# A change to a kernel

A Trainium2 kernel in raw Bass. Each change is traced through the code before it is run; then its result is given, and at the end why.

## The inputs

From the reference program:

~~~python
D_MODEL = 1024
BATCH = 1
SEQ = 512
DEPTH = 2
N_MIXERS = 2
GRID_W = 64
N_MEM = 256
MEM_HEADS = 4
MEM_DH = 64
MEM_W = MEM_HEADS * MEM_DH
NA_HEADS = 12
NA_DH = 64
NA_W = NA_HEADS * NA_DH
WIN_H_MAX = 8
WIN_W = 16
ML_HEADS = 4
ML_DH = 192
ML_W = ML_HEADS * ML_DH
CONV_K = 5
CHUNK = 128
MIX_W = NA_W + MEM_W
N_EXPERTS = 16
N_GROUPS = 4
EXPERTS_PER_GROUP = N_EXPERTS // N_GROUPS
TOP_K = 2
D_EXPERT = 512
MOE_BLOCK = 128
ALPHA = (2 * DEPTH) ** 0.25
BETA = (8 * DEPTH) ** -0.25
LN_EPS = 1e-5
DEPTH_2 = 1
MLA_HEADS = 8
MLA_Q_RANK = 384
MLA_KV_RANK = 256
MLA_NOPE_DIM = 128
MLA_ROPE_DIM = 64
MLA_V_DIM = D_MODEL // MLA_HEADS
ROPE_THETA = 10000.0
Q_BLOCK = 128
DIL_GROUPS = ((128, 1), (512, 4), (2048, 16))
DIL_HEADS = 8
DIL_HEAD_DIM = D_MODEL // DIL_HEADS
N_DIL_HEADS = len(DIL_GROUPS) * DIL_HEADS
REL_BUCKETS = 32
REL_MAX_DIST = 1024
EC_CAPACITY_FACTOR = 2
D_FF_EXPERT = 2 * D_MODEL
N_BRANCHES = 2
NORM_EPS = 1e-6
NEG_INF = -1e30
D_IN = sum(SPLIT_SIZES)
def setup_inputs(seed=0):
    out = dict(first_inputs(seed))
    for name, value in second_inputs(seed + 1).items():
        if name != "x":
            out[name + "_2"] = value
    return out
def setup_inputs(seed=0):
    import zlib
    import numpy as np
    out = dict(_drawn_inputs(seed))
    spreads = {}
    factors = {'mem_ln_g': 5.458,
     'mem_ln_b': 3.253,
     'na_rpb': 5.494,
     'ml_norm_g': 2.85,
     'ml_skip': 4.491,
     'b_ada_2': 4.335,
     'g_norm_mix_2': 8.0,
     'g_q_lat_2': 8.0,
     'g_kv_lat_2': 8.0,
     'w_uq_2': 3.076,
     'rel_bias_2': 3.039,
     'g_norm_ffn_2': 7.894,
     'g_final_2': 2.785}
    for name, (base, spread) in spreads.items():
        noise = np.random.default_rng([zlib.crc32(name.encode()), seed]).standard_normal(out[name].shape)
        drawn = base * np.exp(spread * noise) if base else spread * noise
        out[name] = jnp.asarray(drawn.astype(out[name].dtype))
    for name, factor in factors.items():
        out[name] = (out[name] * factor).astype(out[name].dtype)
    return out
~~~

## The kernel

This version passes the check below. Parts that the changes do not touch are left out, as marked.

~~~python
import math
from contextlib import ExitStack, contextmanager
import numpy as np
import concourse.bass as bass
from concourse import mybir
F32 = mybir.dt.float32
I32 = mybir.dt.int32
U32 = mybir.dt.uint32
ALU = mybir.AluOpType
ACT = mybir.ActivationFunctionType
AX = mybir.AxisListType
ds = bass.ds
P = 128
S = 512
NT = S // P
D = 1024
KD = D // P
# ... lines 18 to 22 left out
GRID_W = 64
N_MEM = 256
# ... lines 25 to 28 left out
WIN_W = 16
# ... lines 30 to 35 left out
N_EXP, N_GRP, EPG = 16, 4, 4
D_EXP = 512
MOE_ROWS, MOE_BLOCKS = 96, 26
SLOT_ROWS = -(-MOE_ROWS * MOE_BLOCKS // 128) * 128
# ... lines 40 to 44 left out
CAP = 2 * S // N_EXP
D_FF = 2048
class Stage:
    def __init__(self, nc, name):
        self.nc, self.name, self.sems, self.ctx = nc, name, [], ExitStack()
    def sb(self, name, shape, dt=F32):
        return self.ctx.enter_context(self.nc.sbuf_tensor(f"{self.name}_{name}", list(shape), dt))
    def ps(self, name, shape=(P, 512)):
        return self.ctx.enter_context(self.nc.psum_tensor(f"{self.name}_{name}", list(shape), F32))
    def sem(self, name):
        s = self.nc.alloc_semaphore(f"{self.name}_{name}")
        self.sems.append(s)
        return s
@contextmanager
def stage(nc, name):
    st = Stage(nc, name)
# ... lines 61 to 90 left out
class WeightSlots:
    def __init__(self, nc, hold, name, slots, width, add):
        sb = lambda n, shape: hold.enter_context(nc.sbuf_tensor(f"{name}_{n}", shape, F32))
        self.w = [sb(f"w{r}", [P, width]) for r in range(slots)]
        self.add = [sb(f"add{r}", [1, 384]) for r in range(slots)] if add else None
        self.ready = [nc.alloc_semaphore(f"{name}_w_ready{r}") for r in range(slots)]
# ... lines 97 to 103 left out
def gemms(nc, name, jobs, side=None, order=None, slots=2, after=None, ahead=None, held=None, begun=0):
# ... lines 105 to 110 left out
    with stage(nc, name) as st:
        ws = held if held else WeightSlots(nc, st.ctx, name, slots, width, any(jb["add"] is not None for jb in jobs))
        w_of, rows_add, w_ready = ws.view, ws.add, ws.ready
# ... lines 114 to 118 left out
        stored = [st.sem(f"stored{r}") for r in range(2)]
# ... lines 120 to 126 left out
        with nc.Block() as block:
# ... lines 128 to 164 left out
                                mm = nc.tensor.transpose(bank[0:wd, u * P:(u + 1) * P], jb["rows"][:, u, lo:lo + wd],
                                                         jb["ident"][:])
# ... lines 167 to 186 left out
            def _(act):
                for n, (jb, j) in enumerate(chunks):
# ... lines 189 to 194 left out
                    for g in range(jb["G"]):
# ... lines 196 to 205 left out
                        else:
                            bank = ps[t % 8][0:jb["op"], 0:jb["ow"]]
                            row = o_of(jb, m % 2)[:, g, :] if jb["sb"] is None else jb["sb"](j, g)
                            if jb["tok"]:
                                bank, row = jb["tok"](bank, row)
# ... lines 211 to 213 left out
            def _(pool):
                for n, (jb, j) in enumerate(chunks):
# ... lines 216 to 218 left out
                    if jb["sb"] is None:
# ... lines 220 to 229 left out
                        pool.dma_start(out, src).then_inc(stored[m % 2], 16)
                    if extra:
                        extra.pool(pool, n)
                    if last and n == last["chunk"]:
                        for r in range(2):
                            if m >= r:
                                pool.wait_ge(stored[r], 16 * len(range(r, m + 1, 2)))
                        last["issue"](pool)
                for r in range(2):
                    if len(saved) > r:
                        pool.wait_ge(stored[r], 16 * len(range(r, len(saved), 2)))
# ... lines 241 to 243 left out
            def _(dve):
                if extra:
                    extra.vector(dve)
def prologue(nc, a, x, xT, memT, condT, ident, strict, ones, iota, pidx, weights):
    MT = N_MEM // P
    with stage(nc, "pro") as st:
        it, pi = st.sb("it", [P, P], I32), st.sb("pi", [P, 1], I32)
        m = st.sb("mem", [P, MT, D])
        rows, gb, sg = st.sb("rows", [2 * KD, P]), st.sb("gb", [P, 2 * KD]), st.sb("sg", [P, KD])
# ... lines 253 to 258 left out
        var_ready, sqrt_ready, m_ready = st.sem("var_ready"), st.sem("sqrt_ready"), st.sem("m_ready")
        x_turned, x_taken, m_turned = st.sem("x_turned"), st.sem("x_taken"), st.sem("m_turned")
        with nc.Block() as block:
            @block.sync
            def _(sp):
                for t in range(MT):
                    sp.dma_start(m[:, t, :], a["mem"][0][t * P:(t + 1) * P, :]).then_inc(m_in[t], 16)
                for t in range(NT):
                    sp.dma_start(x[:, t, :], a["x"][0][t * P:(t + 1) * P, :]).then_inc(x_in[t], 16)
                sp.dma_start(condT[:, :, 0], a["c_P"]).then_inc(c_in, 16)
                sp.dma_start(rows[0:KD, :], a["mem_ln_g"].rearrange("(k p) -> k p", p=P)).then_inc(gb_in, 16)
                sp.dma_start(rows[KD:2 * KD, :], a["mem_ln_b"].rearrange("(k p) -> k p", p=P)).then_inc(gb_in, 16)
                weights(sp)
            @block.gpsimd
            def _(pool):
                nc.gpsimd.iota(it[:], [[1, P]], base=0, channel_multiplier=0)
                nc.gpsimd.iota(pi[:], [[0, 1]], base=0, channel_multiplier=1)
                nc.gpsimd.memset(ones[:], 1.0)
                nc.gpsimd.drain().then_inc(c_ready, 1)
            @block.tensor
            def _(pe):
# ... lines 280 to 289 left out
                nc.tensor.transpose(mp[0][:, 0:2 * KD], rows[:], ident[0:2 * KD, 0:2 * KD]).then_inc(gb_turned, 1)
                pe.wait_ge(m_ready, 1)
# ... lines 292 to 298 left out
            def _(act):
                act.wait_ge(var_ready, 1)
                nc.scalar.activation(sq[:], sq[:], ACT.Sqrt).then_inc(sqrt_ready, 1)
                for n in range(2 * NT):
                    t, c0 = n // 2, n % 2 * 4
                    act.wait_ge(x_turned, n + 1)
                    nc.scalar.activation(xT[:, c0:c0 + 4, t * P:(t + 1) * P], xp[n % 4][:].rearrange("p (c t) -> p c t", t=P),
                                         ACT.Copy).then_inc(x_taken, 1)
                act.wait_ge(c_in, 16)
                nc.scalar.activation(sg[:], condT[:, :, 0], ACT.Sigmoid).then_inc(sig, 1)
            @block.vector
            def _(dve):
# ... lines 311 to 315 left out
                V.tensor_scalar(ident[:], iota[:], pidx[:, 0:1], None, ALU.is_equal).then_inc(id_ready, 1)
# ... lines 317 to 332 left out
                last.then_inc(m_ready, 1)
# ... lines 334 to 343 left out
def pair_attention(nc, name, ident, jobs, clear=None):
# ... lines 345 to 351 left out
    with stage(nc, name) as st:
# ... lines 353 to 367 left out
        with nc.Block() as block:
            @block.sync
            def _(sp):
                for m, (n, jb, p) in enumerate(loads):
                    if m >= NB:
                        sp.wait_ge(s_taken, loads[m - NB][0] + 2)
                    sp.dma_start(bias[m % NB][:], jb["bias_src"](p)).then_inc(b_in[m % NB], 16)
                    if m == NB - 1 and zero_rows:
                        sp.wait_ge(z_ready, 1)
                    if m >= NB - 1:
                        e = len(loads) - NB + 1
                        for rows in zero_rows[len(zero_rows) * (m - NB + 1) // e:len(zero_rows) * (m - NB + 2) // e]:
                            sp.dma_start(rows, z[:]).then_inc(cleared, 16)
                if zero_rows:
                    sp.wait_ge(cleared, 16 * len(zero_rows))
# ... lines 383 to 490 left out
            def _(pool):
                if zero_rows:
                    nc.gpsimd.memset(z[:], 0.0).then_inc(z_ready, 1)
                for s in range(N):
                    pool.wait_ge(rden_ready, s + 1)
                    for e in range(2):
                        v = pr[s % 3][e][:].rearrange("p (b n) -> p b n", b=2)
                        x = nc.gpsimd.tensor_tensor(v, v, rden[:, s % 4, 2 * e:2 * e + 2].unsqueeze(2).to_broadcast([P, 2, 256]),
                                                    ALU.mult)
                    x.then_inc(norm_done, 1)
# ... lines 501 to 505 left out
def closing(nc, name, x, xT, ident, norms, W=None, moe=None, alpha=1.0, gate=None, h=None, router=None, fetch=None):
    E = N_EXP
# ... lines 508 to 512 left out
    with stage(nc, name) as st:
# ... lines 514 to 519 left out
        part = [st.sb(f"part{r}", [P, 512]) for r in range(2)] if gate is not None else None
        rows = [[st.sb(f"row{n}{t}", [P, D]) for t in range(NT)] for n in range(2)] if moe else None
        idx = [st.sb(f"idx{n}", [P, NT], U32) for n in range(2)] if moe else None
# ... lines 523 to 526 left out
        idx_ready, got, scaled = st.sem("idx_ready"), [st.sem(f"got{t}") for t in range(NT)], st.sem("scaled")
# ... lines 528 to 542 left out
        with nc.Block() as block:
# ... lines 544 to 604 left out
            def _(dve):
                V = nc.vector
                def resid(t):
# ... lines 608 to 613 left out
                    for q in range(2):
                        cut = slice(q * 512, (q + 1) * 512)
                        if W is not None:
# ... lines 617 to 620 left out
                            else:
                                if t == 0 and q == 0:
                                    dve.wait_ge(vec_in, 16 * n_vec)
                                V.tensor_mul(part[q][:], o_ps[t % 2][q][:], gt[:, cut]).then_inc(bank_taken, 1)
# ... lines 625 to 666 left out
                if moe:
                    V.tensor_copy(idx[0][:], moe["posA"][:])
                    V.tensor_copy(idx[1][:], moe["posB"][:])
                    V.drain().then_inc(idx_ready, 1)
# ... lines 671 to 681 left out
            def _(act):
                def weigh(t):
                    if moe:
                        act.wait_ge(got[t], 32)
                        nc.scalar.activation(rows[0][t][:], rows[0][t][:], ACT.Copy, scale=moe["wA"][:, t:t + 1]).then_inc(scaled, 1)
# ... lines 687 to 718 left out
            def _(pool):
                if moe:
                    pool.wait_ge(idx_ready, 1)
                    for t in range(NT):
                        for n in range(2):
                            pool.indirect_dma_start(out=rows[n][t][:], out_offset=None, in_=moe["y"],
                                                    in_offset=bass.IndirectOffsetOnAxis(ap=idx[n][:, t:t + 1], axis=0)) \
# ... lines 726 to 734 left out
                        if shift[i] is not None:
                            nc.gpsimd.drain()
                            e = nc.gpsimd.tensor_tensor(y, y, shift[i][:], ALU.add)
                        e.then_inc(y_pool[i], 1)
def ln(gain, shift):
# ... lines 740 to 763 stand in the diff
            def _(sp):
                sp.dma_start(rb[:], bcast_rows(router_b)).then_inc(loaded, 16)
                for n in range(3):
                    moe_load(sp, w0, w0_ready, weights, n, 0)
# ... lines 768 to 789 stand in the diff
                for e in range(E):
# ... lines 791 to 798 stand in the diff
                dve.wait_ge(loaded, 16)
                V.drain()
                V.tensor_tensor(bi[:], sc[:], rb[:].unsqueeze(1).to_broadcast([P, NT, E]), ALU.add)
                V.drain()
                b22 = bi[:].rearrange("p t (g a b) -> p (t g) a b", a=2, b=2)
# ... lines 804 to 814 left out
                def first_max(src, ranks, out, n):
                    wide = [P, NT, n]
# ... lines 817 to 828 left out
                V.tensor_scalar(gone[:], first[:], 1.0, -NEG, ALU.subtract, ALU.mult)
                V.tensor_tensor(grp(bi[:]), grp(bi[:]), flat(first[:]).unsqueeze(2).to_broadcast([P, G, EPG]), ALU.mult)
                V.drain()
                V.tensor_tensor(grp(bi[:]), grp(bi[:]), flat(gone[:]).unsqueeze(2).to_broadcast([P, G, EPG]), ALU.add)
                V.drain()
                first_max(bi, rank_e, oh[0], E)
# ... lines 835 to 841 stand in the diff
                V.tensor_reduce(wA[:], tmp[:], AX.X, ALU.add)
                V.tensor_reduce(wB[:], eq[:], AX.X, ALU.add)
                V.drain()
                V.tensor_add(wsum[:], wA[:], wB[:])
                V.drain()
                V.reciprocal(wsum[:], wsum[:])
                V.drain()
                V.tensor_mul(wA[:], wA[:], wsum[:])
# ... lines 850 to 861 stand in the diff
                V.drain()
                V.tensor_mul(tmp[:], oh[0][:], pos[:])
                V.tensor_mul(eq[:], oh[1][:], pos[:])
                V.drain()
                V.tensor_reduce(posA[:], tmp[:], AX.X, ALU.add)
                V.tensor_reduce(posB[:], eq[:], AX.X, ALU.add)
# ... lines 868 to 874 stand in the diff
                V.tensor_reduce(bl[:], below[:], AX.X, ALU.add)
                V.drain()
                V.tensor_scalar(blk_e[:, 0:B], bl[:], float(E - 1), None, ALU.min)
                V.drain()
                V.tensor_scalar(bl[:, 0:B // 2], iota[:, 0:B // 2], 2.0, ends[:, E - 1:E], ALU.mult, ALU.is_lt)
                V.drain()
                V.tensor_reduce(nbl[:], bl[:, 0:B // 2], AX.X, ALU.add)
                V.drain()
# ... lines 883 to 889 stand in the diff
    lo, hi = slice(0, MAIN), slice(MAIN, P)
    last = MOE_BLOCKS // 2 - 1
    with stage(nc, name) as st:
        xs = [st.sb(f"xs{r}", [MB, D]) for r in range(2)]
        xs_ready = [st.sem(f"xs_ready{r}") for r in range(2)]
        xg = [st.sb(f"xg{r}", [P, KD, MB]) for r in range(2)]
# ... lines 896 to 898 left out
        yb = [st.sb(f"y{r}", [P, 512]) for r in range(2)]
        ytb = [st.sb(f"yt{r}", [P, 256]) for r in range(2)]
        x_ps, h_ps = st.ps("x_ps"), st.ps("h_ps")
        gu_ps = [st.ps(f"gu_ps{r}") for r in range(2)]
        tgu_ps = [st.ps(f"tgu_ps{r}", (P, 256)) for r in range(2)]
        y_ps, ty_ps = st.ps("y_ps"), st.ps("ty_ps", (P, 256))
        turned, xg_copied = st.sem("turned"), st.sem("xg_copied")
        main_ready, tail_ready = st.sem("main_ready"), st.sem("tail_ready")
        act_main, act_tail = st.sem("act_main"), st.sem("act_tail")
# ... lines 908 to 914 stand in the diff
            @block.sync
            def _(sp):
                def rows(b, r):
                    sp.dma_start(xs[r][:], slots_dram[ds(b * MB, MB), :]).then_inc(xs_ready[r], 16)
                def load_pair(i):
                    e = [sp.value_load(blk_e[0:1, ds(2 * i + 2 + r, 1)], min_val=0, max_val=N_EXP - 1) for r in range(2)]
                    for r in range(2):
                        sp.wait_ge(turned, 4 * i + 2 * r + 3)
                        rows(2 * i + 2 + r, r)
                        sp.wait_ge(tail_ready, 2 * i + r + 3)
                        moe_load(sp, w[r], w_ready[r], weights, 0, e[r])
                        moe_load(sp, w[r], w_ready[r], weights, 1, e[r])
                    for r in range(2):
                        sp.wait_ge(down_ready, 2 * i + r + 3)
# ... lines 929 to 942 stand in the diff
                    pe.wait_ge(xg_copied, 2 * b + h + 1)
                    for c in range(4):
                        mm = nc.tensor.transpose(x_ps[:, c * MB:(c + 1) * MB], xs[r][:, (4 * h + c) * P:(4 * h + c + 1) * P],
                                                 ident[0:MB, 0:MB])
                    mm.then_inc(turned, 1)
                def gate_up(i, r):
                    b = 2 * i + r
                    pe.wait_ge(xg_copied, 2 * b + 3)
                    for n in range(2):
                        pe.wait_ge(w_ready[r][n], 16 * i + 16)
# ... lines 953 to 980 left out
                def down(i, r):
                    b = 2 * i + r
                    pe.wait_ge(hT_ready, b + 2)
                    pe.wait_ge(w_ready[r][2], 16 * i + 16)
                    pe.wait_ge(y_copied, b + 1)
# ... lines 986 to 996 left out
                def body(i, more):
                    gate_up(i, 0)
                    turn_x(2 * i + 1, 1, i, 0)
                    gate_up_tail(i, 0)
                    turn_x(2 * i + 1, 1, i, 1)
                    gate_up(i, 1)
# ... lines 1003 to 1017 stand in the diff
            @block.vector
            def _(dve):
                V = nc.vector
                dve.sem_inc(hid_main, 2)
                dve.sem_inc(hid_tail, 2)
                dve.sem_inc(hT_ready, 1)
                n1 = pairs_less_one(dve)
# ... lines 1025 to 1047 left out
                body(n1)
            @block.scalar
            def _(act):
                act.sem_inc(xg_copied, 1)
                act.sem_inc(turned, 1)
# ... lines 1053 to 1063 stand in the diff
                    nc.scalar.activation(sig[r][:], gu_ps[r][lo, :], ACT.Sigmoid)
                    nc.scalar.activation(up[r][:], gu_ps[r][hi, :], ACT.Copy).then_inc(act_main, 1)
                def tail(i, r):
                    act.wait_ge(tail_ready, 2 * i + r + 3)
                    nc.scalar.activation(tsig[r][:], tgu_ps[r][lo, :], ACT.Sigmoid)
# ... lines 1069 to 1079 stand in the diff
                    tail(i, 0)
                    copy_x(2 * i + 1, 1, 1)
                    main(i, 1)
                    tail(i, 1)
                    if more:
                        copy_x(2 * i + 2, 0, 0)
                    rows_out(i, 0)
                    if more:
# ... lines 1088 to 1115 stand in the diff
    with nc.sbuf_tensor(f"escore{i}", [P, NT, N_EXP], F32) as escore:
        closing(nc, f"mix{i}", x, xT, ident, [ln(a["ln_g"][i, 0], a["ln_b"][i, 0])], W=a["w_out"][i], alpha=ALPHA,
                router=(a["router_w"], escore, ACT.Exp, -1.0))
# ... lines 1119 to 1126 stand in the diff
            moe=dict(posA=sbr[0], posB=sbr[1], wA=sbr[2], wB=sbr[3], y=y_dram))
def memory_pairs(memq, mk, mv, xT):
    return pjob(MEM_HEADS // 2, lambda p, u: memq[:, p, u * P:(u + 1) * P], lambda p, u, part: mk[part, p, :],
                lambda h, u, c: mv[:, c, h * MEM_DH:(h + 1) * MEM_DH],
                lambda p, hf, o: (xT[:, NA_W // P + p, hf * 256:(hf + 1) * 256], o), MEM_DH ** -0.5)
def build(nc, a, out):
    def dram(name, shape, dt=F32):
        return nc.dram_tensor(name, list(shape), dt, kind="Internal").ap()
    with ExitStack() as ctx:
        def sb(name, shape, dt=F32):
            return ctx.enter_context(nc.sbuf_tensor(name, list(shape), dt))
        x, xT = sb("x", [P, NT, D]), sb("xT", [P, KD, S])
        ident, strict, ones, iota = (sb(n, [P, P]) for n in ("ident", "strict", "ones", "iota"))
        pidx = sb("pidx", [P, 1])
        sbr = [sb(n, [P, NT]) for n in ("posA", "posB", "wA", "wB")] + [sb("blk_e", [P, MOE_BLOCKS + 1], I32)]
# ... lines 1142 to 1149 left out
        slots = y_dram = dram("slots", [SLOT_ROWS, D])
        start = [min(max(b * WIN_W - WIN_W // 2, 0), GRID_W - SPAN) for b in range(N_CB)]
        with ExitStack() as c0:
            naq, nak = (c0.enter_context(nc.sbuf_tensor(n, [P, NA_W // P, S], F32)) for n in ("naq", "nak"))
            v_na = c0.enter_context(nc.sbuf_tensor("v_na", [P, 2 * N_CB, NA_W], F32))
            with nc.sbuf_tensor("memT", [P, KD, N_MEM], F32) as memT, nc.sbuf_tensor("condT", [P, KD, 1], F32) as condT, \
# ... lines 1156 to 1172 left out
                def weights(sp):
# ... lines 1174 to 1211 left out
def mlstm_inputs(nc, a, xT, ident, ones, pidx, memq, xc, zs, q, k, v, a_tok, e_tok, negm, sel, mask):
# ... lines 1213 to 1225 left out
    with stage(nc, "ml1") as st:
# ... lines 1227 to 1234 left out
        zero = st.sb("zero", [P, P])
# ... lines 1236 to 1242 left out
        with nc.Block() as block:
            @block.sync
            def _(sp):
                sp.dma_start(wg[:], cols[:, :, 2 * ML_W:2 * ML_W + 16]).then_inc(g_in, 16)
                for n, (c0, cw_, G) in enumerate(chunks):
                    if n >= 2:
                        sp.wait_ge(ready, tile_end[n - 2] + 1)
                    sp.dma_start(w[n % 2][:, :, 0:cw_], cols[:, :, c0:c0 + cw_]).then_inc(w_in[n % 2], 16)
                    if n == 0:
                        sp.wait_ge(gb_clear, 1)
                        sp.dma_start(gb[0:NH, :], a["ml_gate_bT"]).then_inc(g_in, 16)
                        sp.dma_start(gb[32:32 + NH, :], a["ml_gate_bT"]).then_inc(g_in, 16)
                        sp.dma_start(cw[:], a["ml_conv_wT"].rearrange("(c p) k -> p c k", p=P)).then_inc(c_in, 16)
                        sp.dma_start(cb[:], a["ml_conv_b"][0].rearrange("(c p) -> p c", p=P), allow_slow_non_contiguous=True).then_inc(c_in, 16)
                    if n == 2:
                        sp.dma_start(wq[:], a["ml_w_qkv"][0].rearrange("s h d e -> s (h d) e")
                                     .rearrange("s (c p) e -> p (s c) e", p=P)).then_inc(wq_in, 16)
            @block.gpsimd
            def _(pool):
                nc.gpsimd.memset(gb[:], 0.0).then_inc(gb_clear, 1)
                nc.gpsimd.memset(gsm[:], 0.0)
                nc.gpsimd.memset(negm[:], 0.0)
                nc.gpsimd.memset(xm[:, :, 0:pad], 0.0)
                nc.gpsimd.memset(xm[:, :, pad + S:], 0.0)
                nc.gpsimd.drain().then_inc(cleared, 1)
                nc.gpsimd.memset(zero[:], 0.0)
                nc.gpsimd.memset(v[:, :, :, ML_DH:ML_DH + 1], 1.0)
                nc.gpsimd.drain()
                nc.gpsimd.affine_select(out=mask[:, 0, :], in_=zero[:], pattern=[[1, P]], compare_op=ALU.is_ge,
                                        fill=NEG, base=0, channel_multiplier=-1)
                nc.gpsimd.affine_select(out=mask[:, 1, :], in_=zero[:], pattern=[[-1, P]], compare_op=ALU.is_ge,
                                        fill=NEG, base=0, channel_multiplier=1).then_inc(mask_ready, 1)
            @block.tensor
            def _(pe):
# ... lines 1277 to 1281 left out
                bank = begin(0)
# ... lines 1283 to 1290 left out
                for m, (c0, cw_, G) in enumerate(chunks):
                    pe.wait_ge(w_in[m % 2], 16 * (m // 2 + 1))
                    for g in range(G):
                        bank = begin(n)
# ... lines 1295 to 1299 left out
                bank = begin(n)
# ... lines 1301 to 1309 left out
                for h in range(NH):
                    for t in range(NT):
                        bank = begin(n)
# ... lines 1313 to 1318 left out
                for h in range(NH):
                    pe.wait_ge(xc_ready, 1 if h < 2 else 2)
                    for s in range(2):
                        for g in range(HC):
                            bank = begin(n)
# ... lines 1324 to 1330 left out
            def _(act):
# ... lines 1332 to 1340 left out
                def z_half(g):
                    for c in range(3 * g, 3 * g + 3):
                        bank = take("z", c)
                        if c >= 2:
                            act.wait_ge(dve_done, c)
                        nc.scalar.activation(sgz[c % 2][:], bank[:], ACT.Sigmoid).then_inc(z_sig, 1)
# ... lines 1347 to 1354 left out
                bank = take("turn", 0)
                nc.scalar.activation(a_tok[:], bank[:, 0:NT * GR], ACT.Copy)
                nc.scalar.activation(e_tok[:], bank[:, NT * GR:2 * NT * GR], ACT.Exp).then_inc(act_done, 1)
# ... lines 1358 to 1419 left out
def mlstm_scan(nc, q, k, v, a_tok, e_tok, negm, sel, mask, hs):
# ... lines 1421 to 1424 left out
    with stage(nc, "scan") as st:
# ... lines 1426 to 1436 left out
        with nc.Block() as block:
            @block.tensor
            def _(pe):
# ... lines 1440 to 1444 left out
                def scores(m):
                    n, d, h, s, lo, hi = units[m]
# ... lines 1447 to 1469 left out
            def _(act):
                for m, (n, d, h, s, lo, hi) in enumerate(units):
                    if m >= 3:
                        act.wait_ge(wt_ready, m - 2)
                    if s == 0:
                        act.wait_ge(diag_ready, n + 1)
                    c0 = s * GR + d * 32 + h
                    bias, x0 = a_tok[:, c0:c0 + 1], (s - lo) * P
                    last = nc.scalar.activation(dec[m % 3][:, x0:x0 + P], diag[n % 2][:, s, :], ACT.Exp, bias=bias)
                    if d == 0 and s < NT - 1:
                        last = nc.scalar.activation(dec[m % 3][:, P:(hi - lo) * P], b_ps[n % 2][:, (s + 1) * P:S], ACT.Exp, bias=bias)
                    if d == 1 and s > 0:
                        last = nc.scalar.activation(dec[m % 3][:, 0:s * P], b_ps[n % 2][:, 0:s * P], ACT.Exp, bias=bias)
                    last.then_inc(dec_ready, 1)
            @block.vector
            def _(dve):
                V = nc.vector
                def masked(n):
# ... lines 1488 to 1490 left out
                    V.tensor_tensor(diag[n % 2][:], b_ps[n % 2][:].rearrange("p (t j) -> p t j", j=P),
                                    mask[:, combos[n][0], :].unsqueeze(1).to_broadcast([P, NT, P]), ALU.add).then_inc(diag_ready, 1)
# ... lines 1493 to 1515 left out
                for m, (n, d, h, s, lo, hi) in enumerate(units):
# ... lines 1517 to 1520 left out
                    V.tensor_mul(wt[m % 2][:, 0:(hi - lo) * P], s_ps[m % 2][:, 0:(hi - lo) * P],
                                 dec[m % 3][:, 0:(hi - lo) * P]).then_inc(wt_ready, 1)
# ... lines 1523 to 1540 left out
            def _(sp):
                sp.dma_start(ng[:], a["ml_norm_g"][0].rearrange("(c p) -> p c", p=P), allow_slow_non_contiguous=True).then_inc(ld, 16)
                sp.dma_start(sk[:], a["ml_skip"][0].rearrange("(c p) -> p c", p=P), allow_slow_non_contiguous=True).then_inc(ld, 16)
            @block.scalar
            def _(act):
                act.wait_ge(var_ready, 1)
                nc.scalar.activation(sq[:], sq[:], ACT.Sqrt).then_inc(sqrt_ready, 1)
# ... lines 1548 to 1576 left out
            def _(pe):
                pe.wait_ge(h_ready, 1)
                for c in range(NCH):
                    if c >= 4:
                        pe.wait_ge(t_free, c - 3)
                    for t in range(NT):
                        mm = nc.tensor.transpose(ps[c % 4][:, t * P:(t + 1) * P], hs[:, t, c * P:(c + 1) * P], ident[:])
                    mm.then_inc(t_ready, 1)
def mlstm_mixer(nc, a, x, xT, cst, mk, mv, memq):
    ident, strict, ones, iota, pidx = cst
    with ExitStack() as ctx:
        def sb(name, shape):
            return ctx.enter_context(nc.sbuf_tensor("ml_" + name, shape, F32))
        xc, zs = sb("xc", [P, NCH, S]), sb("zs", [P, NCH, S])
        hs = sb("hs", [P, NT, ML_W])
        with ExitStack() as inner:
            def si(name, shape):
                return inner.enter_context(nc.sbuf_tensor("mli_" + name, shape, F32))
# ... lines 1595 to 1615 left out
class RelativeBias:
    def __init__(self, nc, a, biases, groups, st, kept=None, space=None):
# ... lines 1618 to 1626 left out
        self.cnt = st.sb("cnt", [P, 1])
        self.mask = st.sb("mask", [P, n])
        given = {**self.kept, **(space or {})}
        self.acc = {g: given[g] if g in given else st.sb(f"acc{g}", [P, DIL_H, BIAS_WIDTH[g]]) for g in groups}
        self.neg = st.sb("neg", [P, FILL if 0 in groups else 4 * P])
        self.ld, self.filled = st.sem("bias_ld"), st.sem("filled")
        self.neg_ready, self.ready, self.stored = st.sem("neg_ready"), st.sem("bias_ready"), st.sem("bias_stored")
# ... lines 1634 to 1639 left out
    def fill(self, pool):
        pool.wait_ge(self.neg_ready, 1)
        for g in self.groups:
            if g == 0:
                flat = self.biases[0].rearrange("(p n) -> p n", p=P)
                for c in range(FILLS):
                    pool.dma_start(flat[:, c * FILL:(c + 1) * FILL], self.neg[:]).then_inc(self.filled, 16)
            if g == 2:
                flat = self.biases[2].rearrange("h p n -> p h n")
                for h in range(DIL_H):
                    pool.dma_start(flat[:, h, :], self.neg[:, 0:4 * P]).then_inc(self.filled, 16)
    def store(self, q, g):
        acc = self.acc[g]
        if g == 0:
            units = self.biases[0].rearrange("(h u p n) -> u p h n", h=DIL_H, u=4, p=P)
            for u in range(4):
                at = u * P - 64 - G0_START[u] + 64
                q.dma_start(units[u][:, :, at:at + BAND], acc[:, :, u * BAND:(u + 1) * BAND]).then_inc(self.stored, 16)
        else:
            blocks = self.biases[2].rearrange("h (c p) (u d i) -> c d p h u i", c=4, u=4, d=4)
            for c in range(4):
                for u in range(4):
                    q.dma_start(blocks[c, c][:, :, u, :], acc[32 * c:32 * c + 32, :, u * 32:(u + 1) * 32]) \
                        .then_inc(self.stored, 16)
        return (4, 0, 16)[g]
# ... lines 1665 to 1684 left out
        V, pk, pq, bucket, rel = self.nc.vector, self.pk, self.pq, self.bucket, self.rel
# ... lines 1686 to 1724 left out
        self.rows, self.pe, self.kp, self.gq, self.gk, self.qpe, self.kpe = rows, pe, kp, gq, gk, qpe, kpe
# ... lines 1726 to 1767 left out
        V, x, mv, sq, rs = self.nc.vector, self.rows, self.mv, self.sq, self.rs
# ... lines 1769 to 1792 left out
        V, ang, kk, cs, sn, gt, tm = self.nc.vector, self.ang, self.kk, self.cs, self.sn, self.gt, self.tm
# ... lines 1794 to 1804 left out
        for part in (TWO_PI_1, TWO_PI_2, TWO_PI_3):
# ... lines 1806 to 1844 left out
        sb = lambda n, shape: hold.enter_context(nc.sbuf_tensor("band_" + n, shape, F32))
        self.sb, self.qks, self.vs, self.mla, self.h = sb, qks, vs, mla, h
# ... lines 1847 to 1931 left out
        y_pool, y_dve, y_turned, y_copied = st.sem("y_pool"), st.sem("y_dve"), st.sem("y_turned"), st.sem("y_copied")
# ... lines 1933 to 1982 left out
                def store(g, half, n):
                    pool.wait_ge(out_done, last_of[n] + 1)
                    cut = slice(half * 4 * P, (half + 1) * 4 * P)
                    for u in range(U):
                        to = dilated_views(g)[1](ogs[g], u)
                        pool.dma_start(to[:, :, cut] if g == 2 else to[:, cut], og[g][:, u, cut]).then_inc(og_stored[g], 16)
# ... lines 1989 to 2246 left out
    E = N_EXP
    with stage(nc, "ecr") as st:
        mx, sm = st.sb("mx", [P, NT]), st.sb("sm", [P, NT])
        aT, rT, chosen, zero = (st.sb(n, [E, S]) for n in ("aT", "rT", "chosen", "zero"))
# ... lines 2251 to 2260 left out
            def _(sp):
                sp.dma_start(gt2[0][:], bcast_rows(gt2[1])).then_inc(vec_in, 16)
                sp.dma_start(gf[0][:], bcast_rows(gf[1])).then_inc(vec_in, 16)
                more(sp)
                sp.wait_ge(vec_in, 32)
            @block.gpsimd
            def _(pool):
                nc.gpsimd.memset(zero[:], 0.0).then_inc(z_ready, 1)
            @block.tensor
            def _(pe):
                pe.wait_ge(a_ready, 1)
                for t in range(NT):
                    mm = nc.tensor.transpose(tp[0:E, t * P:(t + 1) * P], aff[:, t, e_of], ident[:])
                mm.then_inc(at_ready, 1)
                pe.wait_ge(r_ready, 1)
                for t in range(NT):
                    mm = nc.tensor.transpose(rp[:, t * E:(t + 1) * E], rT[:, t * P:(t + 1) * P], ident[0:E, 0:E])
                mm.then_inc(rt_ready, 1)
            @block.scalar
            def _(act):
                act.wait_ge(x_ready, 1)
                nc.scalar.activation(aff[:, :, e_of], aff[:, :, e_of], ACT.Exp).then_inc(e_ready, 1)
                act.wait_ge(at_ready, 1)
                nc.scalar.activation(aT[:], tp[0:E, :], ACT.Copy).then_inc(at_copied, 1)
# ... lines 2285 to 2323 left out
        rows = a["w_down_2"][0][ds(e, 1)].rearrange("a (d p j) n -> p (a d) j n", d=4, p=P)
# ... lines 2325 to 2327 left out
def ec_experts(nc, a, x, h, xT, ident, iota, aff, rank, gt2, gf, out_dram, ring, ring_in):
    E, NS = N_EXP, 4
    PAIRS = E // 2
    TURNS = 2 * EC_STEPS // N_RING
    lo, hi = slice(0, CAP), slice(CAP, P)
# ... lines 2333 to 2337 left out
        xg = st.sb("xg", [P, KD, P])
# ... lines 2339 to 2342 left out
        h_ps = [st.ps(f"h{r}") for r in range(2)]
        y_ps, x_ps = st.ps("yp"), st.ps("x")
# ... lines 2345 to 2349 left out
        down_ready, y_copied = st.sem("down_ready"), st.sem("y_copied")
        comb_ready, comb_copied = st.sem("comb_ready"), st.sem("comb_copied")
        part_ready, added = st.sem("part_ready"), st.sem("added")
        d_ready, sq_ready, root_ready, out_ready, stored = (st.sem(n) for n in ("d_ready", "sq_ready", "root_ready",
                                                                                "out_ready", "stored"))
# ... lines 2355 to 2556 left out
                def copy_x(i, hh):
                    act.wait_ge(gath_ready, 2 * i + hh + 1)
                    nc.scalar.activation(xg[:, hh * 4:hh * 4 + 4, :].rearrange("p c s -> p (c s)"), x_ps[:],
                                         ACT.Copy).then_inc(xg_copied, 1)
# ... lines 2561 to 2585 left out
def second_block(nc, a, x, xT, cst, mod, biases, out, dram, slots, y_dram, sbr):
    ident, strict, ones, iota, pidx = cst
    sh1, sc1, gt1, sh2, sc2, gt2 = (mod[0, n * D:(n + 1) * D] for n in range(6))
    win = a["w_in_2"][0]
    with nc.sbuf_tensor("h", [P, NT, D], F32) as h, ExitStack() as held:
# ... lines 2591 to 2603 left out
        rows = hf[:, 0:NT * n_lat].rearrange("p (t f) -> p t f", t=NT)
# ... lines 2605 to 2639 left out
        sb = lambda n, s_: held.enter_context(nc.sbuf_tensor("ec_" + n, s_, F32))
# ... lines 2641 to 2661 left out
    lo = np.clip(q_cols - WIN_W // 2, 0, GRID_W - WIN_W)[:, :, None]
# ... lines 2663 to 2720 left out
~~~

## The check

Each version is built for the chip and then run in the instruction-level simulator with its race detector on. The run must end, and the outputs must be finite and agree with the reference within bounds. A version can fail by a data race, a semaphore race, a deadlock, NaN or inf, wrong values, a read of memory that it has not written, or a refusal by the build. The simulator fills memory that was never written with NaN and refuses most reads of bytes that still belong to an earlier tile.

## Change 1, to the kernel above

~~~diff
--- before.py
+++ after.py
@@ -740,24 +740,25 @@
     return dict(kind="ln", eps=LN_EPS, gain=gain, shift=shift, one_plus=None)
 def rms(gain, shift, one_plus):
     return dict(kind="rms", eps=EPS2, gain=gain, shift=shift, one_plus=one_plus)
-def route(nc, name, x, escore, router_b, sbr, strict, ones, iota, weights, w0, w0_ready, slots_dram):
+def route(nc, name, escore, router_b, sbr, idx, oneh, strict, ones, iota, weights, w0, w0_ready):
     posA, posB, wA, wB, blk_e = sbr
     with stage(nc, name) as st:
         E, G, B = N_EXP, NT * N_GRP, MOE_BLOCKS
         rb, rank_e = st.sb("rb", [P, E]), st.sb("rank_e", [P, NT, E])
         rank_g = st.sb("rank_g", [P, NT, N_GRP])
         loaded, m_ready, cum_ready = st.sem("loaded"), st.sem("m_ready"), st.sem("cum_ready")
-        idx_ready, put = st.sem("idx_ready"), st.sem("put")
         cm = st.ps("cm")
         sc, bi, tmp, eq, pos, both = (st.sb(n, [P, NT, E]) for n in ("sc", "bi", "tmp", "eq", "pos", "both"))
         oh = [st.sb(f"oh{n}", [P, NT, E]) for n in range(2)]
         hi2, lo2 = st.sb("hi2", [P, G, 2]), st.sb("lo2", [P, G, 2])
         one, two, gs, first, gone = (st.sb(n, [P, NT, N_GRP]) for n in ("one", "two", "gs", "first", "gone"))
         g1, wsum = st.sb("g1", [P, NT]), st.sb("wsum", [P, NT])
-        nb, ends, starts, zero = (st.sb(n, [P, E]) for n in ("nb", "ends", "starts", "zero"))
+        nb, ends, starts = (st.sb(n, [P, E]) for n in ("nb", "ends", "starts"))
+        Q = S // MOE_ROWS
+        acc, thr, over = st.sb("acc", [P, NT + 1, E]), st.sb("thr", [P, Q]), st.sb("over", [P, E, Q])
+        at_b = st.sb("at_b", [P, NT, MOE_ROWS])
         below = st.sb("below", [P, B, E])
         bl, nbl = st.sb("bl", [P, B]), st.sb("nbl", [P, 1])
-        idx = [st.sb(f"idx{n}", [P, NT], U32) for n in range(2)]
         flat = lambda v: v.rearrange("p t e -> p (t e)")
         with nc.Block() as block:
             @block.sync
@@ -768,22 +769,9 @@
             @block.tensor
             def _(pe):
                 pe.wait_ge(m_ready, 1)
-                for t in range(NT):
-                    mm = nc.tensor.matmul(cm[:, NT * E:(NT + 1) * E], ones[:], both[:, t, :], start=(t == 0), stop=(t == NT - 1))
-                for t in range(NT):
-                    for a in range(t):
-                        nc.tensor.matmul(cm[:, t * E:(t + 1) * E], ones[:], both[:, a, :], start=(a == 0), stop=False)
-                    mm = nc.tensor.matmul(cm[:, t * E:(t + 1) * E], strict[:], both[:, t, :], start=(t == 0), stop=True)
-                mm.then_inc(cum_ready, 1)
-            @block.gpsimd
-            def _(pool):
-                pool.wait_ge(idx_ready, 1)
-                for t in range(NT):
-                    for n in range(2):
-                        pool.indirect_dma_start(out=slots_dram, in_=x[:, t, :], in_offset=None,
-                                                out_offset=bass.IndirectOffsetOnAxis(ap=idx[n][:, t:t + 1], axis=0)) \
-                            .then_inc(put, 16)
-                pool.wait_ge(put, 16 * 2 * NT)
+                nc.tensor.matmul(cm[:, 0:NT * E], strict[:], flat(both[:]), start=True, stop=False)
+                nc.tensor.matmul(cm[:, 0:NT * E], ones[:], flat(acc[:, 0:NT, :]), start=False, stop=True)
+                nc.tensor.matmul(cm[:, NT * E:(NT + 1) * E], ones[:], acc[:, NT, :], start=True, stop=True).then_inc(cum_ready, 1)
             @block.vector
             def _(dve):
                 V = nc.vector
@@ -791,8 +779,8 @@
                     V.memset(rank_e[:, :, e:e + 1], float(E - e))
                 for g in range(N_GRP):
                     V.memset(rank_g[:, :, g:g + 1], float(N_GRP - g))
-                V.memset(zero[:], 0.0)
-                V.memset(nb[:], 1.0)
+                V.memset(acc[:, 0, :], 0.0)
+                V.tensor_scalar(thr[:], iota[:, 1:Q + 1], float(MOE_ROWS), None, ALU.mult)
                 V.tensor_scalar(tmp[:], escore[:], 1.0, None, ALU.add)
                 V.drain()
                 V.reciprocal(sc[:], tmp[:])
@@ -835,7 +823,15 @@
                 V.scalar_tensor_tensor(bi[:], oh[0][:], -1e38, bi[:], ALU.mult, ALU.add)
                 V.drain()
                 first_max(bi, rank_e, oh[1], E)
-                V.tensor_add(both[:], oh[0][:], oh[1][:]).then_inc(m_ready, 1)
+                V.tensor_add(both[:], oh[0][:], oh[1][:])
+                V.drain()
+                V.tensor_copy(acc[:, 1, :], both[:, 0, :])
+                V.tensor_add(acc[:, 2, :], both[:, 0, :], both[:, 1, :])
+                V.tensor_add(starts[:], both[:, 2, :], both[:, 3, :])
+                V.drain()
+                V.tensor_add(acc[:, 3, :], acc[:, 2, :], both[:, 2, :])
+                V.tensor_add(acc[:, 4, :], acc[:, 2, :], starts[:])
+                V.drain().then_inc(m_ready, 1)
                 V.tensor_mul(tmp[:], oh[0][:], sc[:])
                 V.tensor_mul(eq[:], oh[1][:], sc[:])
                 V.drain()
@@ -850,12 +846,14 @@
                 V.tensor_mul(wB[:], wB[:], wsum[:])
                 dve.wait_ge(cum_ready, 1)
                 cnt = cm[:, NT * E:(NT + 1) * E]
-                for q in range(1, S // MOE_ROWS + 1):
-                    V.scalar_tensor_tensor(nb[:], cnt, float(q * MOE_ROWS), nb[:], ALU.is_gt, ALU.add)
-                    V.drain()
-                V.tensor_tensor_scan(ends[:], nb[:], zero[:], 0.0, ALU.add, ALU.add)
-                V.drain()
-                V.tensor_sub(starts[:], ends[:], nb[:])
+                V.tensor_tensor(over[:], cnt.unsqueeze(2).to_broadcast([P, E, Q]), thr[:].unsqueeze(1).to_broadcast([P, E, Q]),
+                                ALU.is_gt)
+                V.drain()
+                V.tensor_reduce(nb[:], over[:], AX.X, ALU.add)
+                V.drain()
+                V.tensor_tensor_scan(ends[:], nb[:], ones[:, 0:E], 0.0, ALU.add, ALU.add)
+                V.drain()
+                V.scalar_tensor_tensor(starts[:], ends[:], 1.0, nb[:], ALU.subtract, ALU.subtract)
                 V.drain()
                 V.scalar_tensor_tensor(pos[:], starts[:].unsqueeze(1).to_broadcast([P, NT, E]), float(MOE_ROWS),
                                        cm[:, 0:NT * E].rearrange("p (t e) -> p t e", e=E), ALU.mult, ALU.add)
@@ -868,7 +866,12 @@
                 V.drain()
                 V.tensor_copy(idx[0][:], posA[:])
                 V.tensor_copy(idx[1][:], posB[:])
-                V.drain().then_inc(idx_ready, 1)
+                wide = [P, NT, MOE_ROWS]
+                row_no = iota[:, 0:MOE_ROWS].unsqueeze(1).to_broadcast(wide)
+                V.tensor_tensor(oneh[:], row_no, posA[:].unsqueeze(2).to_broadcast(wide), ALU.is_equal)
+                V.tensor_tensor(at_b[:], row_no, posB[:].unsqueeze(2).to_broadcast(wide), ALU.is_equal)
+                V.drain()
+                V.tensor_add(oneh[:], oneh[:], at_b[:])
                 V.tensor_tensor(below[:], iota[:, 0:B].unsqueeze(2).to_broadcast([P, B, E]),
                                 ends[:].unsqueeze(1).to_broadcast([P, B, E]), ALU.is_ge)
                 V.drain()
@@ -883,7 +886,7 @@
                 V.tensor_scalar(blk_e[:, B:B + 1], nbl[:], 1.0, None, ALU.subtract)
 def moe_load(sp, w, w_ready, weights, n, e):
     sp.dma_start(w[n][:], weights[n][ds(e, 1)].rearrange("a (k p) n -> p (a k) n", p=P)).then_inc(w_ready[n], 16)
-def moe_experts(nc, name, ident, sbr, slots_dram, weights, y_dram, w, w_ready):
+def moe_experts(nc, name, x, ident, sbr, idx, oneh, slots_dram, weights, y_dram, w, w_ready):
     blk_e = sbr[4]
     KF = D_EXP // P
     MB, MAIN, TAIL = MOE_ROWS, 64, 32
@@ -908,7 +911,7 @@
         hid_main, hid_tail = st.sem("hid_main"), st.sem("hid_tail")
         hT_ps_ready, hT_ready = st.sem("hT_ps_ready"), st.sem("hT_ready")
         down_ready, y_copied = st.sem("down_ready"), st.sem("y_copied")
-        stored, yb_free = st.sem("stored"), st.sem("yb_free")
+        stored, put = st.sem("stored"), st.sem("put")
         def pairs_less_one(eng):
             return eng.value_load(blk_e[0:1, MOE_BLOCKS:MOE_BLOCKS + 1], min_val=N_EXP // 2 - 1, max_val=last)
         with nc.Block() as block:
@@ -929,14 +932,21 @@
                         moe_load(sp, w[r], w_ready[r], weights, 2, e[r])
                 n1 = pairs_less_one(sp)
                 second = sp.value_load(blk_e[0:1, 1:2], min_val=0, max_val=N_EXP - 1)
-                rows(0, 0)
-                rows(1, 1)
                 for n in range(3):
                     moe_load(sp, w[1], w_ready[1], weights, n, second)
+                sp.wait_ge(put, 16 * 2 * NT)
+                rows(1, 1)
                 with sp.Fori(0, n1) as i:
                     load_pair(i)
             @block.tensor
             def _(pe):
+                def first_x(h):
+                    bank = (x_ps, h_ps)[h]
+                    for c in range(4):
+                        for t in range(NT):
+                            mm = nc.tensor.matmul(bank[:, c * MB:(c + 1) * MB], x[:, t, (4 * h + c) * P:(4 * h + c + 1) * P],
+                                                  oneh[:, t, :], start=(t == 0), stop=(t == NT - 1))
+                    mm.then_inc(turned, 1)
                 def turn_x(b, r, i, h):
                     if h == 0:
                         pe.wait_ge(xs_ready[r], 16 * i + 16)
@@ -1003,15 +1013,15 @@
                     gate_up_tail(i, 1)
                     turn_h(i, 0)
                     if more:
-                        turn_x(2 * i + 2, 0, i + 1, 0)
+                        turn_x(2 * i + 2, 0, i, 0)
                     down(i, 0)
                     if more:
-                        turn_x(2 * i + 2, 0, i + 1, 1)
+                        turn_x(2 * i + 2, 0, i, 1)
                     turn_h(i, 1)
                     down(i, 1)
                 n1 = pairs_less_one(pe)
-                turn_x(0, 0, 0, 0)
-                turn_x(0, 0, 0, 1)
+                first_x(0)
+                first_x(1)
                 with pe.Fori(0, n1) as i:
                     body(i, True)
                 body(n1, False)
@@ -1053,11 +1063,11 @@
                 act.sem_inc(tail_ready, 2)
                 act.sem_inc(down_ready, 2)
                 act.sem_inc(y_copied, 1)
-                act.sem_inc(yb_free, 2)
+                act.sem_inc(stored, 64)
                 n1 = pairs_less_one(act)
-                def copy_x(b, r, h):
+                def copy_x(b, r, h, bank=x_ps):
                     act.wait_ge(turned, 2 * b + h + 2)
-                    nc.scalar.activation(xg[r][:, 4 * h:4 * h + 4, :].rearrange("p c s -> p (c s)"), x_ps[:, 0:4 * MB],
+                    nc.scalar.activation(xg[r][:, 4 * h:4 * h + 4, :].rearrange("p c s -> p (c s)"), bank[:, 0:4 * MB],
                                          ACT.Copy).then_inc(xg_copied, 1)
                 def main(i, r):
                     act.wait_ge(main_ready, 2 * i + r + 1)
@@ -1069,11 +1079,15 @@
                     nc.scalar.activation(tup[r][:], tgu_ps[r][hi, :], ACT.Copy).then_inc(act_tail, 1)
                 def rows_out(i, r):
                     b = 2 * i + r
-                    act.wait_ge(yb_free, b + 1)
+                    act.wait_ge(stored, 32 * b + 32)
                     act.wait_ge(down_ready, b + 3)
                     nc.scalar.activation(ytb[r][:], ty_ps[:], ACT.Copy)
                     nc.scalar.activation(yb[r][:], y_ps[:], ACT.Copy)
                     nc.scalar.drain().then_inc(y_copied, 1)
+                    act.wait_ge(y_copied, b + 2)
+                    act.dma_start(y_dram[ds(b * MB, MAIN), :].rearrange("s (h n) -> h s n", h=2), yb[r][:]).then_inc(stored, 16)
+                    act.dma_start(y_dram[ds(b * MB + MAIN, TAIL), :].rearrange("s (q n) -> q s n", q=4), ytb[r][:]) \
+                        .then_inc(stored, 16)
                 def body(i, more):
                     main(i, 0)
                     copy_x(2 * i + 1, 1, 0)
@@ -1088,28 +1102,18 @@
                         copy_x(2 * i + 2, 0, 1)
                     rows_out(i, 1)
                 copy_x(0, 0, 0)
-                copy_x(0, 0, 1)
+                copy_x(0, 0, 1, h_ps)
                 with act.Fori(0, n1) as i:
                     body(i, True)
                 body(n1, False)
+                act.wait_ge(stored, 64 * n1 + 128)
             @block.gpsimd
             def _(pool):
-                n1 = pairs_less_one(pool)
-                def store(i, r):
-                    b = 2 * i + r
-                    pool.wait_ge(y_copied, b + 2)
-                    for h, part in enumerate((lo, hi)):
-                        pool.dma_start(y_dram[ds(b * MB, MAIN), h * 512:(h + 1) * 512], yb[r][part, :]).then_inc(stored, 16)
-                    for q in range(4):
-                        pool.dma_start(y_dram[ds(b * MB + MAIN, TAIL), q * 256:(q + 1) * 256],
-                                       ytb[r][q * TAIL:(q + 1) * TAIL, :]).then_inc(stored, 16)
-                    pool.wait_ge(stored, 96 * b + 96)
-                    pool.sem_inc(yb_free, 1)
-                with pool.Fori(0, n1) as i:
-                    for r in range(2):
-                        store(i, r)
-                for r in range(2):
-                    store(n1, r)
+                for t in range(NT):
+                    for n in range(2):
+                        pool.indirect_dma_start(out=slots_dram, in_=x[:, t, :], in_offset=None,
+                                                out_offset=bass.IndirectOffsetOnAxis(ap=idx[n][:, t:t + 1], axis=0)) \
+                            .then_inc(put, 16)
 def moe_layer(nc, i, a, x, xT, cst, slots, y_dram, sbr, norms, h=None):
     ident, strict, ones, iota, pidx = cst
     weights = [a[n][i] for n in ("exp_w_gate", "exp_w_up", "exp_w_down")]
@@ -1119,8 +1123,10 @@
         with ExitStack() as c:
             w = [[c.enter_context(nc.sbuf_tensor(f"moe{i}_w{n}{r}", [P, KD * D_EXP], F32)) for n in range(3)] for r in range(2)]
             w_ready = [[nc.alloc_semaphore(f"moe{i}_w_ready{n}{r}") for n in range(3)] for r in range(2)]
-            route(nc, f"route{i}", x, escore, a["router_b"], sbr, strict, ones, iota, weights, w[0], w_ready[0], slots)
-            moe_experts(nc, f"moe{i}", ident, sbr, slots, weights, y_dram, w, w_ready)
+            idx = [c.enter_context(nc.sbuf_tensor(f"moe{i}_idx{n}", [P, NT], U32)) for n in range(2)]
+            oneh = c.enter_context(nc.sbuf_tensor(f"moe{i}_oneh", [P, NT, MOE_ROWS], F32))
+            route(nc, f"route{i}", escore, a["router_b"], sbr, idx, oneh, strict, ones, iota, weights, w[0], w_ready[0])
+            moe_experts(nc, f"moe{i}", x, ident, sbr, idx, oneh, slots, weights, y_dram, w, w_ready)
             nc.clear_and_free_semaphores(w_ready[0] + w_ready[1])
             nc.all_engine_barrier()
     closing(nc, f"exp{i}", x, xT, ident, norms, alpha=ALPHA, h=h,
~~~

### Trace

1. The diff, in order.
- `route` signature: loses `x` and `slots_dram`; gains `idx`, `oneh`.
- Tiles: `acc` [P,5,16], `thr` [P,5], `over` [P,16,5], `at_b` [P,4,96] added; `zero` and local `idx` gone; semaphores `idx_ready`, `put` leave `route`.
- PE in `route`: the 4 + 10 small matmuls into `cm` become three.
- Pool scatter leaves `route` for `moe_experts`.
- DVE: prefix sums in `acc`, counts via `over`, new scan, new `starts`, one-hot `oneh`.
- SP: `rows(0, 0)` gone; `put` wait before `rows(1, 1)`.
- PE: `first_x` builds block 0 in `x_ps` and `h_ps`; `turn_x` counts for slot 0 drop by one trip.
- ACT: `copy_x` takes a bank; output stores move from Pool to ACT; `yb_free` is replaced by `stored` preloaded with 64.
- `moe_layer`: allocates `idx` and `oneh` across both stages.

2. Prefix sums. `acc[0]=0`, `acc[1]=both0`, `acc[2]=both0+both1`, `acc[3]=acc[2]+both2`, `acc[4]=acc[2]+both2+both3`. Drains separate each dependent pair, and `V.drain().then_inc(m_ready, 1)` covers the last writes. The first matmul (columns 0..63, start) gives the strict rank inside a tile; the second adds `ones` times the prefix. The third, columns 64..79, starts a group in the same bank. PSUM rules in the Trainium skill say a `first_mm` clears written bits, not data; the earlier group has finished, so its sums stand.

3. Block counts. `Q` = 512//96 = 5 and `thr` = 96..480, from iota 1..5. The old `nb` was 1 + count; the new one is the count. The scan adds `ones`, so `ends` accumulates count + 1. `starts` = (ends - 1) - nb is the same value as before. For counts 100 and 50: nb 1, 0; ends 2, 3; starts 0, 2. These agree with the old form.

4. `oneh`. `posA` is the absolute slot, so equality with 0..95 selects exactly block 0. `tensor_add` into `oneh` follows a drain. It is consumed only in the next stage. The stage's closing lines are left out, but the passing code hands `blk_e` across the same boundary.

5. `first_x`. The stationary operand is [128 tokens, 128 features], the moving one [128, 96]; out is [128,96], four times, 384 columns, within one bank. Groups for c=0..3 run in sequence, so each `start` clears only the bits of finished groups. `turned`: 1 preset, then 2, 3. `copy_x(0,0,0)` waits 2 on `x_ps`; `copy_x(0,0,1,h_ps)` waits 3 on `h_ps`. Could PE reuse either bank early? `gate_up(0,0)` waits `xg_copied` 3 = 1 + 2 copies, and `turn_x(1,1,0,0)` waits 2*1+0+1 = 3. Both banks have been taken by then.

6. Input slots. `xs_ready[0]`: the first load is `rows(2,0)` in trip 0, giving 16; `turn_x(2,0,0,0)` waits 16. In trip 1, `rows(4,0)` waits `turned` 7 = 1+2+2+2, after block 2 is turned. `xs_ready[1]`: `rows(1,1)` gives 16, `turn_x(1,1,0,..)` waits 16, and the next trip waits 32. The last `body(n1, False)` turns only block 2*n1+1, loaded in trip n1-1. Counts agree.

7. Can ACT's store of block 0 collide with the scatter? `slots = y_dram` is one tensor, and block 0 no longer reads it, so the danger is real on its face. ACT runs `copy_x(1, 1, 0)` before `rows_out(0, 0)`. That waits `turned` 4, which needs `xs_ready[1]` 16, issued after `sp.wait_ge(put, 16 * 2 * NT)` = 128, the full total of eight scatters. The scatter has landed first.

8. New stores. `yb[r]` is (h s) by n with h of 64 partitions, matching old `lo`/`hi`; `ytb` is (q s) with 32 each. Destination views [2,64,512] and [4,32,256] walk DRAM in the same element order, and `moe_load` already pairs a 2-D side with a 3-D side. Are the ACT writes visible to its own DMA? Drain raises `y_copied` to b+2 and `act.wait_ge(y_copied, b + 2)` follows. Ordered.

9. Reuse of `yb` and `ytb`. The old Pool code waited `96 * b + 96`, every store issued so far, before freeing a buffer. That wait went with the removed block. Now all blocks increment one `stored`, preset 64.
- b=0: wait 32, value 64. Two stores issued; potential 96.
- b=1: wait 64, already satisfied. Two more issued, potential 128; none of block 0's need be complete.
- b=2: wait 32*2+32 = 96, then ACT overwrites `ytb[0]` and `yb[0]`.
At that wait four DMAs may be in flight, and 96 needs only 32 of their 64 increments. Block 1's two stores can supply part of those 32 while block 0's are still reading `yb[0]`.

10. Does another line order block 0's stores before b=2? `down_ready` and `y_copied` concern PE and the copies. SP waits on `turned`, `tail_ready`, `down_ready`, never on `stored`. In between, ACT waits on nothing that depends on DMA completion of the stores. Both pairs share the ACT queue, yet the Trainium skill's DMA page says completion is not FIFO per issuing engine, and that two in-flight DMAs sharing one semaphore can let a wait pass early; it asks for one semaphore per in-flight slot. The kernel's `gemms` does that with `stored[r]`. Nothing closes this one.

11. A middle trip, b=10: wait 352; before it 20 stores give a possible 64+320 = 384. The 32 missing may be any block's, so the ambiguity recurs every time. The end: 64 + 32*(2*n1+2) = 64*n1+128, the exact total, so the final wait is sound.

12. The preset itself: the same DMA page wants a DMA semaphore at 0 at first DMA use, and `act.sem_inc(stored, 64)` precedes the DMAs. It is a secondary doubt on the same semaphore; whether the builder objects is not shown.

13. Weighing. Routing arithmetic, block 0 construction, bank reuse and scatter order all hold. The one fault is the shared `stored` wait in `rows_out` from b=2 on: increments of block 1 can meet a wait meant for block 0. At least eight pairs run (`min_val` 7), so it is reached every time. A race detector should report a semaphore race there, with the overwrite of `yb[0]` as its consequence. The remaining doubt is whether the detector takes stores on one queue as completing in order.

Verdict before the run: it fails with a semaphore race (chance of passing: 21 in 100).

### Result

The version failed with a semaphore race.

~~~text
SemaphoreRace: Activation (I-3625) waits for semaphore $120 moe0_stored >= 96, which can be met by Activation (I-3636) (incremented it to 80), Activation (I-3643) (incremented it to 96) and also by Activation (I-3664) (incremented it to 112), Activation (I-3671) (incremented it to 128): on hardware the wait may pass after either.
~~~

## Trying a fix

Steps 9 to 11 found it. The message's `moe0_stored >= 96` is the wait at b=2. The increments to 80 and 96 fit block 0's two stores, those to 112 and 128 block 1's. The repair tried here gives each buffer slot its own semaphore.

~~~diff
--- before.py
+++ after.py
@@ -912,5 +912,5 @@
         hT_ps_ready, hT_ready = st.sem("hT_ps_ready"), st.sem("hT_ready")
         down_ready, y_copied = st.sem("down_ready"), st.sem("y_copied")
-        stored, put = st.sem("stored"), st.sem("put")
+        stored, put = [st.sem(f"stored{r}") for r in range(2)], st.sem("put")
         def pairs_less_one(eng):
             return eng.value_load(blk_e[0:1, MOE_BLOCKS:MOE_BLOCKS + 1], min_val=N_EXP // 2 - 1, max_val=last)
@@ -1064,5 +1064,6 @@
                 act.sem_inc(down_ready, 2)
                 act.sem_inc(y_copied, 1)
-                act.sem_inc(stored, 64)
+                for r in range(2):
+                    act.sem_inc(stored[r], 32)
                 n1 = pairs_less_one(act)
                 def copy_x(b, r, h, bank=x_ps):
@@ -1080,5 +1081,5 @@
                 def rows_out(i, r):
                     b = 2 * i + r
-                    act.wait_ge(stored, 32 * b + 32)
+                    act.wait_ge(stored[r], 32 * i + 32)
                     act.wait_ge(down_ready, b + 3)
                     nc.scalar.activation(ytb[r][:], ty_ps[:], ACT.Copy)
@@ -1086,7 +1087,7 @@
                     nc.scalar.drain().then_inc(y_copied, 1)
                     act.wait_ge(y_copied, b + 2)
-                    act.dma_start(y_dram[ds(b * MB, MAIN), :].rearrange("s (h n) -> h s n", h=2), yb[r][:]).then_inc(stored, 16)
+                    act.dma_start(y_dram[ds(b * MB, MAIN), :].rearrange("s (h n) -> h s n", h=2), yb[r][:]).then_inc(stored[r], 16)
                     act.dma_start(y_dram[ds(b * MB + MAIN, TAIL), :].rearrange("s (q n) -> q s n", q=4), ytb[r][:]) \
-                        .then_inc(stored, 16)
+                        .then_inc(stored[r], 16)
                 def body(i, more):
                     main(i, 0)
@@ -1107,5 +1108,6 @@
                     body(i, True)
                 body(n1, False)
-                act.wait_ge(stored, 64 * n1 + 128)
+                for r in range(2):
+                    act.wait_ge(stored[r], 32 * n1 + 64)
             @block.gpsimd
             def _(pool):
~~~

Each slot starts at 32 and gains 32 per trip. The wait 32*i+32 is then the exact total of that slot's earlier stores, and its next stores are issued after the wait. The closing count is 32+32*(n1+1) = 32*n1+64. The stage takes one more semaphore, and the preset remains, which the failing run accepted. A second fault in later code could still show, but the printed counts hold, so a pass is likely. Chance of passing: 84 in 100.

The patched version passed the check.

The pass confirms that the race is gone and the outputs agree in the simulator; the patched version was not run on a chip. The patch cures the fault: a slot waits only for its own earlier stores, so the other slot's may stay in flight, and no part of the change is given up. The preset and the closing waits were not tested apart from the other hunks. No other printed place needs the same repair.

## Why change 1 failed

The rule for a wait for at least a count on a shared DMA semaphore decides it: an increment that a wait did not count is safe only when ordered after the wait or after the counted increments, and the Trainium skill's DMA page gives stores from one issuing engine no such order. Before the change, Pool waited for all it had issued before raising `yb_free`, so no later store could contribute. A chip could store wrong rows; that is not run.

The trace in hindsight. The verdict before the run was right, and steps 9 and 10 decided it. The result settles the doubt in step 13 for this wait: here the checker does not take the increments of stores on one queue as landing in order. Step 12's preset doubt is not what the message reports, and the patched version still presets each `stored[r]` to 32 before its first DMA. The DMA page wants 0 there, and the simulator pass does not settle that for a chip. Step 4 leaned on left-out stage-closing lines; the patched version keeps that handover unchanged.

To carry over. When a wait on a shared DMA semaphore no longer asks for every increment issued so far, check whether an increment that it does not count is ordered after the wait or after the counted ones. If it is ordered after neither, wait for every increment issued, as the old Pool code did, or give each in-flight slot its own semaphore, which keeps the lag.
